# A change to a kernel

A Trainium2 kernel in raw Bass. Each change is traced through the code before it is run; then its result is given, and at the end why.

## The inputs

From the reference program:

~~~python
D_MODEL = 1024
BATCH = 1
SEQ = 2048
DEPTH = 1
CHUNK = 64
SSD_EXPAND = 2
SSD_INNER = SSD_EXPAND * D_MODEL
SSD_HEADDIM = 64
SSD_HEADS = SSD_INNER // SSD_HEADDIM
SSD_GROUPS = 4
SSD_STATE = 128
SSD_CONV = 4
SSD_CONV_DIM = SSD_INNER + 2 * SSD_GROUPS * SSD_STATE
DT_MIN = 0.001
DT_MAX = 0.1
SC_WIDTH = D_MODEL
SC_CONV = 3
N_BRANCHES = 2
_S0 = SSD_INNER
_S1 = _S0 + SSD_CONV_DIM
_S2 = _S1 + SSD_HEADS
_S3 = _S2 + SC_WIDTH
_S4 = _S3 + SC_WIDTH
_S5 = _S4 + SC_WIDTH
IN_DIM = _S5 + N_BRANCHES * D_MODEL
IN_SPLITS = (_S0, _S1, _S2, _S3, _S4, _S5)
N_EXPERTS = 32
TOP_K = 4
EXPERT_FF = D_MODEL
SWIGLU_LIMIT = 7.0
SWIGLU_ALPHA = 1.702
DN_ALPHA = (2.0 * DEPTH) ** 0.25
DN_BETA = (8.0 * DEPTH) ** -0.25
LN_EPS = 1e-5
RMS_EPS = 1e-5
N_ADA = 6
kernel_name = 'hybrid_ssd_shortconv_moe_deepnorm'
_drawn_inputs = setup_inputs
def setup_inputs(seed: int = 0) -> dict:
    key = jax.random.key(seed)
    ks = jax.random.split(key, 26)
    L, D = DEPTH, D_MODEL
    def nrm(k, shape, scale):
        return jax.random.normal(k, shape, jnp.float32) * scale
    dt0 = jnp.exp(jax.random.uniform(ks[7], (L, SSD_HEADS), jnp.float32,
                                     minval=math.log(DT_MIN), maxval=math.log(DT_MAX)))
    return {
        'x': nrm(ks[0], (BATCH, SEQ, D), 1.0),
        'c': nrm(ks[1], (BATCH, D), 1.0),
        'w_ada': nrm(ks[2], (L, D, N_ADA * D), D ** -0.5),
        'b_ada': nrm(ks[3], (L, N_ADA * D), 0.02),
        'w_in': nrm(ks[4], (L, D, IN_DIM), D ** -0.5),
        'conv_ssd_w': nrm(ks[5], (L, SSD_CONV, SSD_CONV_DIM), SSD_CONV ** -0.5),
        'conv_ssd_b': nrm(ks[6], (L, SSD_CONV_DIM), 0.02),
        'dt_bias': dt0 + jnp.log(-jnp.expm1(-dt0)),
        'a_log': jnp.log(jax.random.uniform(ks[8], (L, SSD_HEADS), jnp.float32, minval=1.0, maxval=16.0)),
        'd_skip': 1.0 + nrm(ks[9], (L, SSD_HEADS), 0.02),
        'ssd_norm_w': 1.0 + nrm(ks[10], (L, SSD_INNER), 0.02),
        'w_ssd_out': nrm(ks[11], (L, SSD_INNER, D), DN_BETA * SSD_INNER ** -0.5),
        'conv_short_w': nrm(ks[12], (L, SC_CONV, SC_WIDTH), SC_CONV ** -0.5),
        'w_short_out': nrm(ks[13], (L, SC_WIDTH, D), DN_BETA * SC_WIDTH ** -0.5),
        'b_gate': nrm(ks[14], (L, N_BRANCHES * D), 0.02),
        'w_o': nrm(ks[15], (L, D, D), DN_BETA * D ** -0.5),
        'ln1_g': 1.0 + nrm(ks[16], (L, D), 0.02),
        'ln1_b': nrm(ks[17], (L, D), 0.02),
        'w_router': nrm(ks[18], (L, D, N_EXPERTS), D ** -0.5),
        'b_router': nrm(ks[19], (L, N_EXPERTS), 0.01),
        'w_gu': nrm(ks[20], (L, N_EXPERTS, D, 2 * EXPERT_FF), D ** -0.5),
        'b_gu': nrm(ks[21], (L, N_EXPERTS, 2 * EXPERT_FF), 0.02),
        'w_down': nrm(ks[22], (L, N_EXPERTS, EXPERT_FF, D), DN_BETA * EXPERT_FF ** -0.5),
        'b_down': nrm(ks[23], (L, N_EXPERTS, D), 0.02),
        'ln2_g': 1.0 + nrm(ks[24], (L, D), 0.02),
        'ln2_b': nrm(ks[25], (L, D), 0.02),
    }
def setup_inputs(seed=0):
    import zlib
    import numpy as np
    out = dict(_drawn_inputs(seed))
    spreads = {}
    factors = {'conv_ssd_b': 8.0,
     'd_skip': 25.625,
     'ssd_norm_w': 24.592,
     'b_gate': 8.0,
     'b_router': 4.356,
     'b_gu': 8.0,
     'b_down': 8.0,
     'ln2_g': 8.285,
     'ln2_b': 8.033}
    for name, (base, spread) in spreads.items():
        noise = np.random.default_rng([zlib.crc32(name.encode()), seed]).standard_normal(out[name].shape)
        drawn = base * np.exp(spread * noise) if base else spread * noise
        out[name] = __import__('jax').numpy.asarray(drawn.astype(out[name].dtype))
    for name, factor in factors.items():
        out[name] = (out[name] * factor).astype(out[name].dtype)
    return out
~~~

## The kernel

This version passes the check below. Parts that the changes do not touch are left out, as marked.

~~~python
import math
from contextlib import ExitStack
import concourse.bass as bass
from concourse import mybir
F32 = mybir.dt.float32
F32R = mybir.dt.float32r
I32 = mybir.dt.int32
F16 = mybir.dt.float16
U32 = mybir.dt.uint32
ALU = mybir.AluOpType
ACT = mybir.ActivationFunctionType
AX = mybir.AxisListType
P = 128
D = 1024
SEQ = 2048
KD = D // P
TT = SEQ // P
INNER = 2 * D
HEADS = 32
HD = 64
# ... lines 21 to 23 left out
CONV = 4
SCONV = 3
EXPERTS = 32
TOPK = 4
FF = D
# ... lines 29 to 31 left out
DN_ALPHA = 2.0 ** 0.25
EPS = 1e-5
BANK = 512
# ... lines 35 to 45 left out
MOE_TILES = SEQ * TOPK // P + EXPERTS
# ... lines 47 to 50 left out
ADA_G1, ADA_SH2, ADA_SC2, ADA_G2 = range(4)
# ... lines 52 to 55 left out
def wait(eng, sem, value):
    if isinstance(value, int) and value <= 0:
        return
    eng.wait_ge(sem, value)
def apart(eng, S):
    eng.sem_inc(S.passed, 1)
# ... lines 62 to 85 left out
        self.eng, self.sem, self.n, self.k = eng, sem, 0, 0
# ... lines 87 to 95 left out
    def sb(name, shape, dt=F32):
        return ctx.enter_context(nc.sbuf_tensor(f"{phase}_{name}", shape, dt))
# ... lines 98 to 106 left out
class Rows:
    GROUP = 4
    W = GROUP * BANK
# ... lines 110 to 113 left out
        sb, ps = stack(ctx, nc, "mod")
# ... lines 115 to 126 left out
    def store(self, pool, S, g):
        pool.wait_ge(self.row_added, g)
        for j in range(self.GROUP):
            b = (g - 1) * self.GROUP + j
            apart(pool, S)
            pool.dma_start(S.ada_d[0:1, b * BANK:(b + 1) * BANK], self.strip(self.bias[g - 1], j)).then_inc(self.row_out, 16)
        pool.wait_ge(self.row_out, 16 * self.GROUP * g)
def steps_of(pe, M, h_hi, h_lo, cols, ks=range(KD)):
# ... lines 135 to 140 left out
def project_bank(pe, S, w_hi, w_lo, h_hi, h_lo, b, ks=range(KD)):
    cols = slice(b * BANK, (b + 1) * BANK)
# ... lines 143 to 146 left out
def front(nc, A, S, sem, sems, M, h_hi, h_lo):
    with ExitStack() as ctx:
        sb, ps = stack(ctx, nc, "nin")
        R = 4
        GROUP = 4
        W = GROUP * BANK
# ... lines 153 to 163 left out
        mv = [sb(f"mv{i}", [P, 2]) for i in range(R)]
        sd = [sb(f"sd{i}", [P, 1]) for i in range(R)]
        rs = [sb(f"rs{i}", [P, 1]) for i in range(R)]
# ... lines 167 to 169 left out
        KH = KD // 2
        psT = [ps(f"t{i}", [P, KH, P]) for i in range(2)]
        psC = S.psP0[:, 3 * BANK:3 * BANK + BANK // P * GROUP].rearrange("p (m j) -> p m j", j=GROUP)
        x_in = sems("nin_x", R)
        small_in, col_in, consts, silu_done, first_kept, turned, biased, table, bias_in, bias_zero, plus_one, dt_rounded, dt_split = (
# ... lines 175 to 177 left out
        halves, stats, sqrt_done, inverse, normed, transposed, modulated, rounded, split = (
            sem(f"nin_{n}") for n in ("halves", "stats", "sqrt", "inverse", "normed", "transposed", "modulated", "rounded", "split"))
        def chunks_with(t):
            return range(PARTS + 2 * t, PARTS + 2 * t + 2)
        with nc.Block() as block:
# ... lines 183 to 308 left out
            def _(act):
                def root(t):
# ... lines 311 to 347 left out
            def _(dve):
# ... lines 349 to 363 left out
                def low(t):
                    dve.wait_ge(rounded, t + 1)
                    cols = slice(t * P, (t + 1) * P)
# ... lines 367 to 379 left out
                shift, scale = slice(SH1, SH1 + KD), slice(SC1, SC1 + KD)
# ... lines 381 to 401 left out
def decay(nc, A, S, sem, sems, M, h_hi, h_lo):
    with ExitStack() as ctx:
        sb, ps = stack(ctx, nc, "dec")
        W = TT * HEADS
# ... lines 406 to 412 left out
        zero = sb("zero", [P, W])
# ... lines 414 to 419 left out
        dt_done, link, exp_a, exp_v, ln_u, la_ready, sums, turned, copied, tail = (
# ... lines 421 to 497 left out
        sb, _ = stack(ctx, nc, "prj")
# ... lines 499 to 520 left out
        S.yo, S.late = S.kept("y", [P, 2, BANK]), S.kept("late", [P, 3, BANK])
        scan_tiles(nc, A, S, sem, sems, h_hi, h_lo, w_hi, w_lo, gb, w_split, done, load_w, round_w, split_w)
def whole_tiles(nc, A, S, sem, sems, h_hi, h_lo, w_hi, w_lo, gb, params, w_split, done, load_w, round_w, split_w):
    with ExitStack() as ctx:
        sb, ps = stack(ctx, nc, "prj")
# ... lines 526 to 533 left out
        stored = sems("prj_stored", 2)
        filled, act_out, act_part, drained, link = (
            sem("prj_filled"), sem("prj_act_out"), sem("prj_act_part"), sem("prj_drained"), sem("prj_link"))
        zero = sb("zero", [P, D])
# ... lines 538 to 556 left out
        with nc.Block() as block:
# ... lines 558 to 599 left out
            def _(act):
# ... lines 601 to 606 left out
                def xbc(n, i, s):
                    ahead(n, s)
                    wait(act, stored[s], 8 * (ROW_XBC + i - s))
                    act.activation(ob[s][:], psP[s][:], ACT.Identity, bias=cb[:, bass.ds(i, 1)],
                                   scale=cw[:, bass.ds(i * CONV + CONV - 1, 1)]).then_inc(act_part, 1)
                    act.wait_ge(drained, n + 1)
                    act.activation(ob[s][:], ob[s][:], ACT.Silu).then_inc(act_out, 1)
                def z(n, i, s):
                    ahead(n, s)
                    act.wait_ge(stored[s], 8 * (Z_STORED + i - s))
                    if isinstance(i, int) and i == N_Z - 1:
                        for b in range(TB):
                            cols = slice(b * BANK, (b + 1) * BANK)
# ... lines 620 to 689 left out
            def _(pool):
                def store(m, s):
                    apart(pool, S)
                    pool.dma_start(S.rows_d[bass.ds(m * P, P), :], ob[s][:]).then_inc(stored[s], 16)
                def xbc(n, i, s):
                    pool.wait_ge(act_out, n + 1)
                    store(ROW_XBC + i, s)
                def z(n, i, s):
                    if isinstance(i, int) and i == N_Z - 1:
                        return
                    pool.wait_ge(act_out, n + (1 - 2 * N_SC))
                    store(ROW_Z + i, s)
                def short(n, i, s, part):
                    if part == 1:
                        pool.wait_ge(link, i * SCONV + (N_XBC * (CONV - 2) + SCONV))
# ... lines 705 to 714 stand in the diff
        GT = HG * HD // P
        UNITS = GROUPS * TT
        TB = SEQ // BANK
# ... lines 718 to 734 left out
        yo = [S.yo[:, i, :].rearrange("p (a t) -> p a t", a=GT) for i in range(2)]
# ... lines 736 to 739 left out
        psB = ps("b", [P, BANK])
# ... lines 741 to 772 left out
        with nc.Block() as block:
            @block.sync
            def _(sp):
                def load_x(u):
                    g, c = place(u)
                    s, cols = u % 2, slice(c * P, (c + 1) * P)
# ... lines 779 to 827 left out
            def _(pe):
# ... lines 829 to 854 left out
                def back(u):
# ... lines 856 to 862 left out
                    for h in range(HG):
                        rows, cols = slice(h % 2 * HD, (h % 2 + 1) * HD), slice(h // 2 * P, (h // 2 + 1) * P)
# ... lines 865 to 887 left out
            def _(act):
# ... lines 889 to 910 left out
                def keep_gate(B):
                    if not is_q(B):
# ... lines 913 to 915 left out
                        gate = n // 3 * 2 + n % 3
# ... lines 917 to 1011 left out
def branches(nc, A, S, sem, sems):
    with ExitStack() as ctx:
        sb, ps = stack(ctx, nc, "brn")
# ... lines 1015 to 1031 left out
        ta, stored = S.ta, S.mixin_out
# ... lines 1033 to 1035 left out
        psB = [ps(f"b{i}", [P, BANK]) for i in range(2)]
# ... lines 1037 to 1039 left out
        nw_in, rounded, low, summed, w_rounded, w_split, item_used, unit_done, ss_done, root_done, rstd_ready, part_a, \
            part_b, scaled, combined, gates_on = (sem(f"brn_{n}") for n in (
# ... lines 1042 to 1050 left out
        with nc.Block() as block:
# ... lines 1052 to 1112 left out
            def _(pool):
                def store(u, n, s, tb):
                    pool.wait_ge(combined, u + 1)
                    apart(pool, S)
                    pool.dma_start(S.mixin_d[bass.ds(n * P, P), tb * BANK:(tb + 1) * BANK], ta[s][:]).then_inc(stored[s], 16)
# ... lines 1118 to 1249 left out
def mix_out(nc, A, S, sem, sems):
    with ExitStack() as ctx:
        sb, ps = stack(ctx, nc, "mix")
        wo_hi = sb("wo_hi", [P, KD, D], F32R)
        wo_lo = sb("wo_lo", [P, KD, D], F32R)
        lg = sb("ln_g", [P, D])
        lb = sb("ln_b", [P, D])
# ... lines 1257 to 1259 left out
        def pair(name, shape, dt=F32):
            return [sb(f"{name}{i}", shape, dt) for i in range(2)]
        mt, mt_hi, mt_lo = S.m, pair("m_hi", [P, KD, P], F32R), pair("m_lo", [P, KD, P], F32R)
        R = 4
        C = 4
        def ring(name, shape, dt=F32):
            return [sb(f"{name}{i}", shape, dt) for i in range(R)]
# ... lines 1267 to 1272 stand in the diff
        psM = [ps(f"m{i}", [P, D]) for i in range(2)]
        KH = KD // 2
        psT = [ps(f"t{i}", [P, KH, P]) for i in range(2)]
        psL = ps("logits", [P, BANK])
        psR = ps("rank", [P, TT * EXPERTS])
        iota_e = sb("iota_e", [P, EXPERTS])
        idx, idxf = sb("idx", [P, 8], U32), sb("idxf", [P, TOPK])
        strict, ones = sb("strict", [P, P], F16), sb("ones", [P, P], F16)
        past = [sb(f"past{i}", [P, EXPERTS], F16) for i in range(C)]
# ... lines 1282 to 1288 stand in the diff
        CHOICE = 6
        m_rounded, m_split, mixed, gated, summed, halves, stats, root1, inv1, centred1, x1_ready, halves2, stats2, \
            root2, inv2, centred2, h_ready, turned, h_kept, routed, logits = (sem(f"mix_{n}") for n in (
                "m_rounded", "m_split", "mixed", "gated", "summed", "halves", "stats", "root1", "inv1", "centred1",
                "x1", "halves2", "stats2", "root2", "inv2", "centred2", "h", "turned", "h_kept", "routed", "logits"))
        with nc.Block() as block:
            @block.sync
            def _(sp):
# ... lines 1297 to 1318 left out
                for t in range(2, TT):
                    if t == TT - BANK // P:
                        for part in S.mixin_out:
                            sp.wait_ge(part, 16 * (D // P * SEQ // BANK // 2 - 1))
# ... lines 1323 to 1328 left out
            def _(pool):
                pool.iota(iota_e[:], [[1, EXPERTS]], base=0, channel_multiplier=0, allow_small_or_imprecise_dtypes=True).then_inc(made, 1)
                pool.memset(ones[:], 1.0).then_inc(made, 1)
                pool.memset(past[0][:], 0.0).then_inc(made, 1)
                pool.wait_ge(made, 3)
                pool.affine_select(out=strict[:], in_=ones[:], pattern=[[1, P]], compare_op=ALU.is_gt, fill=0.0,
# ... lines 1335 to 1350 stand in the diff
                def round_m(t):
                    act.wait_ge(t_in[t % 2], 16 * (t // 2 + 1))
                    wait(act, mixed, 2 * (t - 1))
                    act.copy(mt_hi[t % 2][:], mt[t % 2][:]).then_inc(m_rounded, 1)
                def first_root(t):
                    act.wait_ge(stats, t + 1)
                    act.activation(sd[t % R][:], mv[t % R][:, 1:2], ACT.Sqrt, bias=S.eps[:]).then_inc(root1, 1)
# ... lines 1358 to 1363 stand in the diff
                        act.wait_ge(turned, 2 * t + half + 1)
                        act.copy(hT[t % 2][:, half * KH:(half + 1) * KH, :], psT[half][:]).then_inc(h_kept, 1)
                round_m(0)
                for k in range(KD):
                    act.wait_ge(wo_in[k % NWO], 16 * (k // NWO + 1))
                    act.copy(wo_hi[:, k, :], wo[k % NWO][:]).then_inc(wo_rounded, 1)
                for t in range(TT + 2):
# ... lines 1371 to 1373 left out
                        first_root(t - 1)
                    if t >= 2:
# ... lines 1376 to 1381 stand in the diff
                    s, cols = t % 2, slice(half * BANK, (half + 1) * BANK)
                    for n, (x, w) in enumerate(((mt_hi, wo_hi), (mt_hi, wo_lo), (mt_lo, wo_hi))):
                        last = pe.matmul(psM[s][:, cols], x[s][:, k, :], w[:, k, cols], start=(k == 0 and n == 0),
# ... lines 1385 to 1416 left out
                def rank(q):
                    cols = slice(q * EXPERTS, (q + 1) * EXPERTS)
# ... lines 1419 to 1424 left out
                def count():
# ... lines 1426 to 1445 left out
            def _(dve):
# ... lines 1447 to 1449 left out
                def residual(t):
# ... lines 1451 to 1455 left out
                    for part in range(parts):
                        cols = slice(part * D // parts, (part + 1) * D // parts)
# ... lines 1458 to 1462 left out
                def first_moments(t):
                    s = t % R
                    for half in range(2):
                        dve.wait_ge(summed, t + 1 + (half if t == TT - 1 else 0))
                        dve.bn_stats(st[s][:, half, :], r[:, half * BANK:(half + 1) * BANK]).then_inc(halves, 1)
                def first_centre(t):
                    s = t % R
                    dve.wait_ge(halves, 2 * (t + 1))
                    apart(dve, S)
                    dve.bn_aggr(mv[s][:], st[s][:]).then_inc(stats, 1)
                    dve.wait_ge(stats, t + 1)
                    dve.scalar_tensor_tensor(out=r[:], in0=r[:], scalar=mv[s][:, 0:1], in1=lg[:], op0=ALU.subtract,
                                             op1=ALU.mult).then_inc(centred1, 1)
                def first_scale(t):
                    s = t % R
                    dve.wait_ge(root1, t + 1)
# ... lines 1479 to 1485 stand in the diff
                    s = t % R
                    dve.wait_ge(x1_ready, t + 1)
                    for half in range(2):
                        dve.bn_stats(st2[s][:, half, :], x1[s][:, half * BANK:(half + 1) * BANK]).then_inc(halves2, 1)
                def second_centre(t):
# ... lines 1491 to 1495 left out
                    wait(dve, h_out[s], 16 * (t // R))
                    wait(dve, turned, 2 * (t - R + 1))
# ... lines 1498 to 1586 left out
def route(nc, A, S, sem, sems):
    with ExitStack() as ctx:
        sb, ps = stack(ctx, nc, "rt")
# ... lines 1590 to 1621 left out
        iotas, link, negated, exped, dense_ready, owned, owners, tabled, flagged, rowed, token_picks, listed = (
# ... lines 1623 to 1625 left out
        with nc.Block() as block:
            @block.gpsimd
            def _(pool):
# ... lines 1629 to 1632 left out
                pool.iota(spare[:], [[1, 1]], base=SEQ, channel_multiplier=1, allow_small_or_imprecise_dtypes=True).then_inc(iotas, 1)
            @block.tensor
            def _(pe):
                pe.wait_ge(owned, 1)
                pe.matmul(psE[:, 0:P], te_wide[:], S.ident[:], start=True, stop=True).then_inc(owners, 1)
                for j in range(J):
                    pe.wait_ge(token_picks, j // TOPK + 1)
                    pe.wait_ge(rowed, j // (J // G) + 1)
                    last = pe.matmul(psK[:, 0:MOE_COLS], pick_row[:, j, :], pick_col[:, j, :], start=j == 0, stop=j == J - 1)
# ... lines 1642 to 1647 stand in the diff
                for c, dst in enumerate(S.w_gu):
                    sp.dma_start(dst[:], A["w_gu_t"][bass.ds(own * GU_ROWS + c * P, P), :]).then_inc(S.gu_in[c], 16)
                sp.wait_ge(dense_ready, 1)
                apart(sp, S)
                sp.dma_start(S.dense_d.rearrange("(t p e) o -> p t (e o)", p=P, e=E),
                             S.dense[:].rearrange("p (t e) -> p t e", e=E)).then_inc(S.dense_out, 16)
            @block.scalar
            def _(act):
                act.wait_ge(negated, 1)
                for t in range(TT):
                    act.activation(grown[:, t, :], S.logits[:, t * E:(t + 1) * E], ACT.Exp, bias=least[:, t:t + 1]).then_inc(exped, 1)
# ... lines 1659 to 1664 left out
            def _(dve):
# ... lines 1666 to 1716 left out
                W = J // G
# ... lines 1718 to 1750 left out
def experts(nc, A, S, sem, sems):
    with ExitStack() as ctx:
        sb, ps = stack(ctx, nc, "moe")
        F2 = 2 * FF
        KF = FF // P
# ... lines 1756 to 1760 left out
        w_gu = S.w_gu
        w_dn = [sb(f"w_dn{k}", [P, CHUNK * U]) for k in range(DL)]
        b_gu, xs, rows, home_i = S.b_gu, S.xs, S.rows, S.home_i
# ... lines 1764 to 1777 stand in the diff
                sem(f"moe_{n}") for n in (
                    "bgu_in", "picked", "gu_hi", "gu_lo", "dn_hi", "dn_lo", "gu_used",
                    "dn_used", "h_turned", "h_hi", "h_lo", "g_added", "u_added", "u_cut", "gated",
                    "sig", "act", "a_turned", "a_hi", "a_lo", "rows_kept"))
        LEAD = 6
        AHEAD = 3
        def tiles(eng, step):
            count = eng.value_load(S.tiles[0:1, 0:1], min_val=SEQ * TOPK // P, max_val=MOE_TILES)
            def at(r, lag, fn, *more):
                if isinstance(r, int) and r < lag:
# ... lines 1788 to 1799 left out
        with nc.Block() as block:
            @block.gpsimd
            def _(pool):
                def fetch_tokens(i):
# ... lines 1804 to 1808 left out
                    pool.indirect_dma_start(xs[:], None, S.h2_d, bass.IndirectOffsetOnAxis(ap=tok_i[:], axis=0)).then_inc(x_in, 16)
                def store(i):
# ... lines 1811 to 1818 stand in the diff
                def fetch_prob(i):
                    wait(pool, rows_kept, i)
                    wait(pool, prob_in, 16 * i)
                    if isinstance(i, int) and i == 0:
                        pool.wait_ge(S.dense_out, 16)
# ... lines 1824 to 1827 left out
                    pool.indirect_dma_start(prob[:], None, S.dense_d, bass.IndirectOffsetOnAxis(ap=prob_i[:], axis=0)).then_inc(prob_in, 16)
                def step(at):
                    at(4, store)
                    at(3, fetch_prob)
                    at(0, fetch_tokens)
                count = tiles(pool, step)
# ... lines 1834 to 1955 left out
            def _(dve):
# ... lines 1957 to 1961 left out
                def gu_ahead(i):
                    if isinstance(i, int) and i == 0:
                        for n in range(AHEAD):
                            gu_unit(i, n)
                def gu_unit(i, n):
                    dve.wait_ge(gu_hi, GU * i + n + 1)
                    dve.tensor_tensor(w_lo[n % NB][:], raw(w_gu, n), w_hi[n % NB][:].bitcast(F32), ALU.subtract).then_inc(gu_lo, 1)
                def dn(i, units):
                    for n in units:
                        b = (GU + n) % NB
                        dve.wait_ge(dn_hi, DN * i + n + 1)
                        dve.tensor_tensor(w_lo[b][:], raw(w_dn, n), w_hi[b][:].bitcast(F32), ALU.subtract).then_inc(dn_lo, 1)
# ... lines 1974 to 1979 stand in the diff
                    dve.tensor_tensor(up[:], psG[:, FF:F2], b_gu[:, FF:F2], ALU.add).then_inc(u_added, 1)
                def gate_up(i):
                    dve.wait_ge(u_added, i + 1)
                    dve.tensor_scalar(up[:], up[:], LIMIT + 1.0, 1.0 - LIMIT, ALU.min, ALU.max).then_inc(u_cut, 1)
                    dve.wait_ge(u_cut, i + 1)
                    dve.wait_ge(g_added, i + 1)
                    dve.scalar_tensor_tensor(out=up[:], in0=gate[:], scalar=LIMIT, in1=up[:], op0=ALU.min, op1=ALU.mult).then_inc(gated, 1)
                def activate(i):
                    dve.wait_ge(sig_done, i + 1)
                    dve.wait_ge(gated, i + 1)
                    dve.scalar_tensor_tensor(out=up[:], in0=gate[:], scalar=SIG_AT_LIMIT, in1=up[:], op0=ALU.min, op1=ALU.mult).then_inc(act_ready, 1)
# ... lines 1991 to 2014 left out
            def _(sp):
# ... lines 2016 to 2037 left out
                def fetch_bias_gu(i):
                    fetch(i, [(b_gu, lambda e: S.b_gu_d[bass.ds(e, 1), :].to_broadcast([P, F2]), bgu_in, u_added, i)])
# ... lines 2040 to 2043 left out
                count = tiles(sp, step)
                for landed, past in ((gu_in, 16), (dn_in, 0), ([bgu_in], 16)):
                    for part in landed:
                        sp.wait_ge(part, 16 * count + past)
# ... lines 2048 to 2129 stand in the diff
                    for c in range(D // BANK):
                        cols = slice(c * BANK, (c + 1) * BANK)
                        pe.matmul(psB[t % B][:, cols], d_part[:, t * P:(t + 1) * P], b_part[:, cols], start=False, stop=True).then_inc(added, 1)
            @block.scalar
            def _(act):
# ... lines 2135 to 2163 stand in the diff
                        dve.bn_stats(st[s][:, half, :], psB[t % B][:, half * BANK:(half + 1) * BANK]).then_inc(halves, 1)
# ... lines 2165 to 2198 stand in the diff
        def sem(name):
            in_use.append(nc.alloc_semaphore(name=name))
            return in_use[-1]
# ... lines 2202 to 2205 left out
        def sems(name, n):
            return [sem(f"{name}{i}") for i in range(n)]
        def dram(name, shape, dt=F32):
            return nc.dram_tensor(name, shape, dt).ap()
        S = Shared()
        S.passed = nc.alloc_semaphore(name="passed")
        S.ada_d = dram("ada_scratch", (1, 4 * D))
        S.rows_d = dram("rows_scratch", (N_ROWS * P, SEQ))
# ... lines 2214 to 2220 stand in the diff
        S.dense_d = dram("dense_scratch", (SEQ * EXPERTS, 1))
        sb, _ = stack(top, nc, "keep")
        S.ident = sb("ident", [P, P])
        S.tri = sb("tri", [P, P])
        S.ones = sb("ones", [P, P])
        S.eps = sb("eps", [P, 1])
        S.bank_stores, S.y_stores = N_LATE * SEQ // BANK // 3, GROUPS * TT // 2
        S.y_out, S.bank_out, S.brn_w_in = ([nc.alloc_semaphore(name=f"{name}{i}") for i in range(n)]
                                           for name, n in (("y_out", 2), ("bank_out", 3), ("brn_w", 3)))
# ... lines 2230 to 2233 left out
        S.prj_w = kept("w0", [P, KD, P])
        S.brn_w, S.w0 = [S.prj_w], []
# ... lines 2236 to 2238 left out
        S.w_hi0, S.w_lo0 = S.w0
        with ExitStack() as ctx:
# ... lines 2241 to 2247 left out
            with ExitStack() as hctx:
# ... lines 2249 to 2256 left out
                S.psP0 = ps("p0", [P, SEQ])
                first_sbuf = hctx.enter_context(ExitStack())
                S.heads = first_sbuf.enter_context(nc.sbuf_tensor("first_heads", [HEADS, SEQ], F32, side="right"))
# ... lines 2260 to 2263 left out
                with ExitStack() as dctx:
                    M = Rows(dctx, nc, S, sem)
                    front(nc, A, S, sem, sems, M, h_hi, h_lo)
                    decay(nc, A, S, sem, sems, M, h_hi, h_lo)
# ... lines 2268 to 2276 stand in the diff
        S.expert = sb("expert", [P, MOE_COLS], I32)
        S.fresh = sb("fresh", [P, MOE_COLS], I32)
        S.tiles = sb("tiles", [P, 3], I32)
        with ExitStack() as mctx:
            sb, _ = stack(mctx, nc, "mix")
            S.wo, S.m = [sb(f"wo{i}", [P, D]) for i in range(4)], [sb(f"m{i}", [P, KD, P]) for i in range(2)]
            S.ta, S.mixin_out = [sb(f"out{i}", [P, BANK]) for i in range(2)], sems("brn_stored", 2)
            S.last_out = sem("brn_last_stored")
            S.wo_in, S.m_in = sems("mix_wo", 4), sems("mix_in", 2)
            in_use.extend(S.y_out + S.bank_out + S.brn_w_in)
            branches(nc, A, S, sem, sems)
# ... lines 2288 to 2293 stand in the diff
        S.spent = in_use[:]
# ... lines 2295 to 2304 stand in the diff
        combine(nc, A, S, sem, sems, out)
        in_use.append(S.passed)
        release_semaphores()
def layouts(i):
# ... lines 2309 to 2318 left out
    def col_tiles(w, width=P):
        rows, n = w.shape
# ... lines 2321 to 2358 left out
    arrays, A = {}, {}
# ... lines 2360 to 2362 left out
        A[name] = nc.dram_tensor(f"in_{name}", a.shape, mybir.dt.from_np(a.dtype), kind="ExternalInput").ap()
# ... lines 2364 to 2367 left out
~~~

## The check

Each version is built for the chip and then run in the instruction-level simulator with its race detector on. The run must end, and the outputs must be finite and agree with the reference within bounds. A version can fail by a data race, a semaphore race, a deadlock, NaN or inf, wrong values, a read of memory that it has not written, or a refusal by the build. The simulator fills memory that was never written with NaN and refuses most reads of bytes that still belong to an earlier tile. The race detector takes semaphore waits and drains, with what follows from them, as order. Queue order serves between TensorE's matmuls and transposes, except in the row-tile case below; on another engine it does not order a compute instruction's write after an earlier compute instruction's read, whatever the distance. It also counts as data races, when nothing orders them, two engines on one PSUM bank and 32-partition quadrant, reads included; two matmuls from different row tiles of one tiling mode into one bank and quadrant; and two Pool instructions in which different Q7 cores both read or both write the same 16 partitions, the cores being counted from each operand's start partition. A wait on an engine's compute instruction covers its earlier compute instructions. Most reads of SBUF or PSUM bytes last written under another tensor's name are refused, padding included.

## Change 1, to the kernel above

~~~diff
--- before.py
+++ after.py
@@ -705,10 +705,9 @@
                         store(ROW_Q + i, s)
                 pool.memset(zero[:], 0.0).then_inc(zeroed, 1)
                 pool.wait_ge(zeroed, 1)
-                for t in range(TT + 1):
-                    pool.dma_start(S.sum_d[t * P:(t + 1) * P, :], zero[:]).then_inc(filled, 16)
+                pool.dma_start(S.sum_d[SEQ:SEQ + P, :], zero[:]).then_inc(filled, 16)
                 kinds(pool, xbc, z, short)
-                pool.wait_ge(filled, 16 * (TT + 1))
+                pool.wait_ge(filled, 16)
 def scan_tiles(nc, A, S, sem, sems, h_hi, h_lo, w_hi, w_lo, gb, w_split, done, load_w, round_w, split_w):
     with ExitStack() as ctx:
         sb, ps = stack(ctx, nc, "ssd")
@@ -1267,6 +1266,7 @@
         wr = sb("w_router", [P, KD, EXPERTS])
         br = sb("b_router", [P, EXPERTS])
         xt, r, x1, xn = ring("x", [P, D]), sb("r", [P, D]), ring("x1", [P, D]), ring("xn", [P, D])
+        ax = pair("ax", [P, D])
         st, mv, sd, rs = ring("st", [P, 2, 6]), ring("mv", [P, 2]), ring("sd", [P, 1]), ring("rs", [P, 1])
         st2, mv2, sd2, rs2 = ring("st2", [P, 2, 6]), ring("mv2", [P, 2]), ring("sd2", [P, 1]), ring("rs2", [P, 1])
         hT = [wo[i][:].rearrange("p (k t) -> p k t", k=KD) for i in range(2)]
@@ -1282,7 +1282,8 @@
         ranks = sb("ranks", [P, TOPK, EXPERTS])
         par_in, wo_rounded, wo_split = (sem(f"mix_{n}") for n in ("params", "wo_rounded", "wo_split"))
         wo_in, t_in = S.wo_in, S.m_in
-        x1_out, h_out = sems("mix_x1_out", R), sems("mix_h_out", R)
+        ax_out, h_out = sems("mix_ax_out", 2), sems("mix_h_out", R)
+        x1_scaled = sem("mix_x1_scaled")
         x_in = sems("mix_x_in", R)
         made, choice, ranked, weighed, rank_kept, counted = (sem(f"mix_{n}") for n in (
             "made", "choice", "ranked", "weighed", "rank_kept", "counted"))
@@ -1335,16 +1336,17 @@
                                    base=0, channel_multiplier=-1).then_inc(made, 1)
                 def store(t):
                     s = t % R
-                    pool.wait_ge(x1_ready, t + 1)
+                    pool.wait_ge(x1_scaled, t + 1)
                     apart(pool, S)
-                    pool.dma_start(S.x1_d[t * P:(t + 1) * P, :], x1[s][:]).then_inc(x1_out[s], 16)
+                    pool.dma_start(S.sum_d[t * P:(t + 1) * P, :], ax[t % 2][:]).then_inc(ax_out[t % 2], 16)
                     pool.wait_ge(h_ready, t + 1)
                     apart(pool, S)
                     pool.dma_start(S.h2_d[t * P:(t + 1) * P, :], xn[s][:]).then_inc(h_out[s], 16)
                 for t in range(TT):
                     store(t)
+                for s in range(2):
+                    pool.wait_ge(ax_out[s], 16 * TT // 2)
                 for s in range(R):
-                    pool.wait_ge(x1_out[s], 16 * TT // R)
                     pool.wait_ge(h_out[s], 16 * TT // R)
             @block.scalar
             def _(act):
@@ -1358,6 +1360,10 @@
                 def second_root(t):
                     act.wait_ge(stats2, t + 1)
                     act.activation(sd2[t % R][:], mv2[t % R][:, 1:2], ACT.Sqrt, bias=S.eps[:]).then_inc(root2, 1)
+                def scale_x1(t):
+                    act.wait_ge(x1_ready, t + 1)
+                    wait(act, ax_out[t % 2], 16 * (t // 2))
+                    act.activation(ax[t % 2][:], x1[t % R][:], ACT.Identity, scale=DN_ALPHA).then_inc(x1_scaled, 1)
                 def keep_h(t):
                     wait(act, routed, t - 1)
                     for half in range(2):
@@ -1376,6 +1382,7 @@
                         keep_h(t - 2)
                     if 1 <= t <= TT:
                         second_root(t - 1)
+                        scale_x1(t - 1)
             @block.tensor
             def _(pe):
                 def mix_step(t, half, k):
@@ -1479,7 +1486,7 @@
                     dve.reciprocal(rs[s][:], sd[s][:]).then_inc(inv1, 1)
                     dve.wait_ge(inv1, t + 1)
                     dve.wait_ge(centred1, t + 1)
-                    wait(dve, x1_out[s], 16 * (t // R))
+                    wait(dve, x1_scaled, t - R + 1)
                     dve.scalar_tensor_tensor(out=x1[s][:], in0=r[:], scalar=rs[s][:], in1=lb[:], op0=ALU.mult,
                                              op1=ALU.add).then_inc(x1_ready, 1)
                 def second_moments(t):
@@ -1642,6 +1649,7 @@
                 last.then_inc(listed, 1)
             @block.sync
             def _(sp):
+                sp.dma_start(S.g2[:], S.ada_d[0, ADA_G2 * D:(ADA_G2 + 1) * D].partition_broadcast(P)).then_inc(S.g2_in, 16)
                 sp.wait_ge(tabled, 1)
                 apart(sp, S)
                 own = sp.value_load(S.expert[0:1, 0:1], min_val=0, max_val=E - 1)
@@ -1764,14 +1772,14 @@
         w_hi, w_lo = ([sb(f"{n}{i}", [P, U], F32R) for i in range(NB)] for n in ("w_hi", "w_lo"))
         hT_hi, hT_lo = sb("hT_hi", [P, KD, P], F32R), sb("hT_lo", [P, KD, P], F32R)
         aT_hi, aT_lo = sb("aT_hi", [P, KF, P], F32R), sb("aT_lo", [P, KF, P], F32R)
-        gate, up = sb("gate", [P, FF]), sb("up", [P, FF])
         tok_i = sb("tok_i", [P, 1], I32)
         psG = ps("gu", [P, F2])
         psD = ps("down", [P, D])
         psT = ps("t", [P, KD, P])
         prob_i, prob = sb("prob_i", [P, 1], I32), sb("prob", [P, 1])
+        gate, up = sb("gate", [P, FF]), sb("up", [P, FF])
         prob_at, prob_in = sem("moe_prob_at"), sem("moe_prob")
-        x_in, stored, homed = sem("moe_x"), S.stored, sem("moe_homed")
+        x_in, stored, homed, rows_gated = sem("moe_x"), S.stored, sem("moe_homed"), sem("moe_rows_gated")
         gu_in, dn_in = S.gu_in, sems("moe_dn_in", DL)
         bgu_in, picked, gu_hi, gu_lo, dn_hi, dn_lo, gu_used, dn_used, h_turned, \
             h_hi, h_lo, g_added, u_added, u_cut, gated, sig_done, act_ready, a_turned, a_hi, a_lo, rows_kept = (
@@ -1811,8 +1819,12 @@
                     wait(pool, stored, 16 * i)
                     apart(pool, S)
                     pool.tensor_copy(home_i[:], S.slot_home[:, bass.ds(i, 1)]).then_inc(homed, 1)
+                    if isinstance(i, int) and i == 0:
+                        pool.wait_ge(S.g2_in, 16)
+                    pool.wait_ge(rows_kept, i + 1)
+                    pool.tensor_tensor(rows[:], rows[:], S.g2[:], ALU.mult).then_inc(rows_gated, 1)
                     pool.wait_ge(homed, i + 1)
-                    pool.wait_ge(rows_kept, i + 1)
+                    pool.wait_ge(rows_gated, i + 1)
                     apart(pool, S)
                     pool.indirect_dma_start(S.sum_d, bass.IndirectOffsetOnAxis(ap=home_i[:], axis=0), rows[:], None,
                                             compute_op=ALU.add).then_inc(stored, 16)
@@ -1974,6 +1986,8 @@
                 def add_bias(i):
                     dve.wait_ge(gu_used, GU * (i + 1))
                     dve.wait_ge(bgu_in, 16 * (i + 1))
+                    if isinstance(i, int) and i == 0:
+                        dve.wait_ge(S.dense_out, 16)
                     wait(dve, act_ready, i)
                     dve.tensor_tensor(gate[:], psG[:, 0:FF], b_gu[:, 0:FF], ALU.add).then_inc(g_added, 1)
                     wait(dve, a_turned, i)
@@ -2048,82 +2062,88 @@
                         apart(sp, S)
                 sp.wait_ge(gu_lo, GU * count)
                 apart(sp, S)
-                for t in range(TT):
-                    sp.dma_start(S.rows_of(t), S.x1_d[t * P:(t + 1) * P, :]).then_inc(S.x1_in[t // 4], 16)
-                sp.wait_ge(u_added, count)
+                sp.wait_ge(S.dense_out, 16)
                 apart(sp, S)
-                sp.dma_start(b_gu[:, 0:D], S.ada_d[0, ADA_G2 * D:(ADA_G2 + 1) * D].partition_broadcast(P)).then_inc(S.last_in, 16)
-                sp.dma_start(b_gu[:, D:F2], A["ln2_g"][0].partition_broadcast(P)).then_inc(S.last_in, 16)
-                sp.wait_ge(x_in, 16 * count + 32)
-                apart(sp, S)
-                sp.dma_start(xs[:], A["ln2_b"][0].partition_broadcast(P)).then_inc(S.last_in, 16)
+                for i in range(3):
+                    sp.dma_start(S.dense3[:, :, i, :], S.dense_d.rearrange("(t p e) o -> p t (e o)", p=P, e=EXPERTS)).then_inc(S.dense_in, 16)
+                for i in range(3):
+                    sp.dma_start(S.b_dn[i * EXPERTS:(i + 1) * EXPERTS, :], A["b_down"]).then_inc(S.bdn_in, 16)
+                sp.dma_start(S.last_g, A["ln2_g"][0].partition_broadcast(P)).then_inc(S.last_in, 16)
+                sp.dma_start(S.last_b, A["ln2_b"][0].partition_broadcast(P)).then_inc(S.last_in, 16)
 def combine(nc, A, S, sem, sems, out):
     with ExitStack() as ctx:
         sb, ps = stack(ctx, nc, "fin")
         R = 6
         Y = 4
         B = 4
+        LAST = TT - 1
         def ring(name, n, shape, dt=F32):
             return [sb(f"{name}{i}", shape, dt) for i in range(n)]
         acc, yo = ring("acc", R, [P, D]), ring("y", Y, [P, D])
         st, mv, sd, rs = (ring(n, Y, w) for n, w in (("st", [P, 2, 6]), ("mv", [P, 2]), ("sd", [P, 1]), ("rs", [P, 1])))
-        g2, lg, lb = S.b_gu[:, 0:D], S.b_gu[:, D:2 * D], S.xs[:]
+        g2, lg, lb, b_dn = S.g2, S.last_g, S.last_b, S.b_dn
         E3 = 3 * EXPERTS
-        b_dn = sb("b_dn", [E3, D])
         b_part = sb("b_part", [E3, D], F32R)
         b_high = sb("b_high", [E3, D], F32R)
-        dense3 = sb("dense3", [P, TT, 3, EXPERTS])
         d_part = sb("d_part", [E3, SEQ], F32R)
         d_high = sb("d_high", [E3, SEQ], F32R)
-        alpha = sb("alpha", [P, P])
         sums = ps("sums", [P, B * D])
         psT = sums[0:E3, 2 * D:2 * D + SEQ]
         psB = [sums[:, i * D:(i + 1) * D] for i in range(B)]
-        bdn_in, alpha_ready, bdn_gated, copied, bdn_high, bdn_ready, turned, dense_high, dense_ready, taken, gated, added, \
-            halves, stats, root, inverse, centred, ready = (sem(f"fin_{n}") for n in (
-                "b_dn", "alpha", "b_dn_gated", "copied", "b_dn_high", "b_dn_ready", "turned", "dense_high", "dense_ready",
-                "taken", "gated", "added", "halves", "stats", "root", "inverse", "centred", "ready"))
+        bdn_gated, bdn_high, bdn_ready, turned, dense_high, dense_ready, taken, added, \
+            halves, stats, root, inverse, centred, scaled, ready, last_ready = (sem(f"fin_{n}") for n in (
+                "b_dn_gated", "b_dn_high", "b_dn_ready", "turned", "dense_high", "dense_ready",
+                "taken", "added", "halves", "stats", "root", "inverse", "centred", "scaled", "ready", "last_ready"))
         row_in, stored = sems("fin_rows", R), sems("fin_stored", Y)
         with nc.Block() as block:
             @block.gpsimd
             def _(pool):
-                pool.wait_ge(S.last_in, 48)
-                for t in range(TT):
-                    pool.wait_ge(row_in[t % R], 16 * (t // R + 1))
-                    pool.tensor_tensor(acc[t % R][:], acc[t % R][:], g2, ALU.mult).then_inc(gated, 1)
+                pool.wait_ge(S.last_in, 32)
+                for t in range(LAST):
+                    pool.wait_ge(scaled, t + 1)
+                    pool.tensor_tensor(yo[t % Y][:], yo[t % Y][:], lb, ALU.add).then_inc(ready, 1)
             @block.sync
             def _(sp):
                 def load_acc(t):
                     wait(sp, taken, t - R + 1)
                     apart(sp, S)
                     sp.dma_start(acc[t % R][:], S.sum_d[t * P:(t + 1) * P, :]).then_inc(row_in[t % R], 16)
-                for i in range(3):
-                    sp.dma_start(b_dn[i * EXPERTS:(i + 1) * EXPERTS, :], A["b_down"]).then_inc(bdn_in, 16)
+                def store(t):
+                    if t < LAST:
+                        sp.wait_ge(ready, t + 1)
+                    else:
+                        sp.wait_ge(last_ready, 1)
+                    apart(sp, S)
+                    sp.dma_start(out[t * P:(t + 1) * P, :], yo[t % Y][:]).then_inc(stored[t % Y], 16)
                 count = sp.value_load(S.tiles[0:1, 0:1], min_val=SEQ * TOPK // P, max_val=MOE_TILES)
                 sp.wait_ge(S.stored, 16 * count)
                 apart(sp, S)
+                for t in range(R):
+                    load_acc(t)
                 for t in range(TT):
-                    load_acc(t)
+                    if t + R < TT:
+                        load_acc(t + R)
+                    store(t)
+                for s in range(Y):
+                    sp.wait_ge(stored[s], 16 * TT // Y)
+                    apart(sp, S)
             @block.tensor
             def _(pe):
-                pe.wait_ge(copied, 3)
+                def rows_of(t):
+                    pe.wait_ge(row_in[t % R], 16 * (t // R + 1))
+                    for c in range(D // BANK):
+                        cols = slice(c * BANK, (c + 1) * BANK)
+                        last = pe.matmul(psB[t % B][:, cols], S.ident[:], acc[t % R][:, cols], start=True, stop=False)
+                    last.then_inc(taken, 1)
+                pe.wait_ge(S.dense_in, 48)
                 for t in range(TT):
-                    last = pe.transpose(psT[:, t * P:(t + 1) * P], dense3[:, t, :, :].rearrange("p a e -> p (a e)"), S.ident[:])
+                    last = pe.transpose(psT[:, t * P:(t + 1) * P], S.dense3[:, t, :, :].rearrange("p a e -> p (a e)"), S.ident[:])
                 last.then_inc(turned, 1)
-                pe.wait_ge(alpha_ready, 1)
                 for t in range(TT):
                     if t == 2:
                         pe.wait_ge(dense_ready, 2)
-                    wait(pe, ready, t - B + 1)
-                    pe.wait_ge(S.x1_in[t // 4], 64)
-                    for c in range(D // BANK):
-                        cols = slice(c * BANK, (c + 1) * BANK)
-                        pe.matmul(psB[t % B][:, cols], alpha[:], S.rows_of(t)[:, cols], start=True, stop=False)
-                    pe.wait_ge(gated, t + 1)
-                    for c in range(D // BANK):
-                        cols = slice(c * BANK, (c + 1) * BANK)
-                        last = pe.matmul(psB[t % B][:, cols], S.ident[:], acc[t % R][:, cols], start=False, stop=False)
-                    last.then_inc(taken, 1)
+                    wait(pe, scaled, t - B + 1)
+                    rows_of(t)
                     if t == 0:
                         pe.wait_ge(dense_ready, 2)
                         pe.wait_ge(bdn_ready, 3)
@@ -2135,29 +2155,27 @@
                 def take_root(t):
                     act.wait_ge(stats, t + 1)
                     act.activation(sd[t % Y][:], mv[t % Y][:, 1:2], ACT.Sqrt, bias=S.eps[:]).then_inc(root, 1)
-                def store(t):
-                    act.wait_ge(ready, t + 1)
-                    apart(act, S)
-                    act.dma_start(out[t * P:(t + 1) * P, :], yo[t % Y][:]).then_inc(stored[t % Y], 16)
+                def scale(t):
+                    act.wait_ge(centred, t + 1)
+                    act.wait_ge(inverse, t + 1)
+                    wait(act, stored[t % Y], 16 * (t // Y))
+                    act.activation(yo[t % Y][:], psB[t % B], ACT.Identity, scale=rs[t % Y][:, 0:1]).then_inc(scaled, 1)
+                act.wait_ge(bdn_gated, 1)
+                act.copy(b_high[:], b_dn).then_inc(bdn_high, 1)
                 act.wait_ge(turned, 1)
                 act.copy(d_high[:], psT).then_inc(dense_high, 1)
-                act.wait_ge(bdn_gated, 1)
-                act.copy(b_high[:], b_dn[:]).then_inc(bdn_high, 1)
-                act.wait_ge(dense_high, 1)
-                act.copy(d_part[0:2 * EXPERTS, :], d_high[0:2 * EXPERTS, :].bitcast(F32)).then_inc(dense_ready, 1)
                 act.wait_ge(bdn_high, 1)
                 act.copy(b_part[0:EXPERTS, :], b_high[0:EXPERTS, :].bitcast(F32)).then_inc(bdn_ready, 1)
                 act.copy(b_part[2 * EXPERTS:E3, :], b_high[2 * EXPERTS:E3, :].bitcast(F32)).then_inc(bdn_ready, 1)
-                for t in range(TT + 3):
-                    if t < TT:
-                        take_root(t)
-                    if t >= 3:
-                        store(t - 3)
-                for s in range(Y):
-                    act.wait_ge(stored[s], 16 * TT // Y)
+                act.wait_ge(dense_high, 1)
+                act.copy(d_part[0:2 * EXPERTS, :], d_high[0:2 * EXPERTS, :].bitcast(F32)).then_inc(dense_ready, 1)
+                for t in range(TT):
+                    take_root(t)
+                    if t > 0:
+                        scale(t - 1)
             @block.vector
             def _(dve):
-                def blend(t):
+                def moments(t):
                     s = t % Y
                     for half in range(2):
                         dve.wait_ge(added, 2 * t + half + 1)
@@ -2165,34 +2183,34 @@
                     dve.wait_ge(halves, 2 * (t + 1))
                     apart(dve, S)
                     dve.bn_aggr(mv[s][:], st[s][:]).then_inc(stats, 1)
-                def finish(t):
-                    s = t % Y
+                def invert(t):
                     dve.wait_ge(root, t + 1)
-                    dve.reciprocal(rs[s][:], sd[s][:]).then_inc(inverse, 1)
-                    dve.scalar_tensor_tensor(out=psB[t % B], in0=psB[t % B], scalar=mv[s][:, 0:1], in1=lg, op0=ALU.subtract,
+                    dve.reciprocal(rs[t % Y][:], sd[t % Y][:]).then_inc(inverse, 1)
+                def centre(t):
+                    dve.wait_ge(stats, t + 1)
+                    dve.scalar_tensor_tensor(out=psB[t % B], in0=psB[t % B], scalar=mv[t % Y][:, 0:1], in1=lg, op0=ALU.subtract,
                                              op1=ALU.mult).then_inc(centred, 1)
-                    dve.wait_ge(centred, t + 1)
-                    dve.wait_ge(inverse, t + 1)
-                    wait(dve, stored[s], 16 * (t // Y))
-                    dve.scalar_tensor_tensor(out=yo[s][:], in0=psB[t % B], scalar=rs[s][:], in1=lb, op0=ALU.mult,
-                                             op1=ALU.add).then_inc(ready, 1)
-                for i in range(3):
-                    dve.tensor_copy(dense3[:, :, i, :], S.dense[:].rearrange("p (t e) -> p t e", e=EXPERTS)).then_inc(copied, 1)
-                dve.tensor_scalar(alpha[:], S.ident[:], DN_ALPHA, None, ALU.mult).then_inc(alpha_ready, 1)
-                dve.wait_ge(bdn_in, 48)
-                dve.wait_ge(S.last_in, 48)
-                dve.tensor_tensor(b_dn[:], b_dn[:], g2[0:E3, :], ALU.mult).then_inc(bdn_gated, 1)
+                dve.wait_ge(S.bdn_in, 48)
+                dve.wait_ge(S.g2_in, 16)
+                dve.tensor_tensor(b_dn, b_dn, g2[0:E3, :], ALU.mult).then_inc(bdn_gated, 1)
                 low, mid = slice(2 * EXPERTS, E3), slice(EXPERTS, 2 * EXPERTS)
-                dve.wait_ge(dense_high, 1)
-                dve.tensor_tensor(d_part[low, :], psT[low, :], d_high[low, :].bitcast(F32), ALU.subtract).then_inc(dense_ready, 1)
                 dve.wait_ge(bdn_high, 1)
                 dve.wait_ge(bdn_gated, 1)
                 dve.tensor_tensor(b_part[mid, :], b_dn[mid, :], b_high[mid, :].bitcast(F32), ALU.subtract).then_inc(bdn_ready, 1)
-                for t in range(TT + 1):
-                    if t < TT:
-                        blend(t)
+                dve.wait_ge(dense_high, 1)
+                dve.tensor_tensor(d_part[low, :], psT[low, :], d_high[low, :].bitcast(F32), ALU.subtract).then_inc(dense_ready, 1)
+                dve.wait_ge(S.last_in, 32)
+                for t in range(TT):
+                    moments(t)
                     if t > 0:
-                        finish(t - 1)
+                        invert(t - 1)
+                    centre(t)
+                invert(LAST)
+                dve.wait_ge(inverse, TT)
+                dve.wait_ge(centred, TT)
+                wait(dve, stored[LAST % Y], 16 * (LAST // Y))
+                dve.scalar_tensor_tensor(out=yo[LAST % Y][:], in0=psB[LAST % B], scalar=rs[LAST % Y][:], in1=lb, op0=ALU.mult,
+                                         op1=ALU.add).then_inc(last_ready, 1)
 def build(nc, A, out):
     with ExitStack() as top:
         in_use = []
@@ -2214,7 +2232,6 @@
         S.sums_d = dram("sums_scratch", (1, TT * HEADS * P))
         S.y_d = dram("y_scratch", (INNER, SEQ))
         S.mixin_d = dram("mixin_scratch", (D, SEQ))
-        S.x1_d = dram("x1_scratch", (SEQ, D))
         S.h2_d = dram("h2_scratch", (SEQ, D))
         S.b_gu_d = dram("b_gu_scratch", (EXPERTS, 2 * FF))
         S.sum_d = dram("sum_scratch", (SEQ + P, D))
@@ -2268,9 +2285,6 @@
                 project(nc, A, S, sem, sems, h_hi, h_lo, first_psum, first_sbuf)
         release_semaphores()
         sb, _ = stack(top, nc, "keep")
-        S.probs = sb("probs", [P, TT * TOPK])
-        S.logits = sb("logits", [P, TT * EXPERTS])
-        S.dense = S.logits
         S.slot_token = sb("slot_token", [P, MOE_COLS], I32)
         S.slot_home = sb("slot_home", [P, MOE_COLS], I32)
         S.slot_prob = sb("slot_prob", [P, MOE_COLS], I32)
@@ -2288,6 +2302,8 @@
             across.close()
             def routed(name, shape, dt=F32):
                 return routing.enter_context(nc.sbuf_tensor(f"route_{name}", shape, dt, side="right"))
+            S.logits = routed("logits", [P, TT * EXPERTS])
+            S.dense = S.logits
             S.hot, S.chosen = routed("hot", [P, TT, TOPK, EXPERTS], F16), routed("chosen", [P, TT, EXPERTS], F16)
             S.top, S.rank, S.count = routed("top", [P, TT, 8]), routed("rank", [P, TT * TOPK]), routed("count", [P, EXPERTS])
             mix_out(nc, A, S, sem, sems)
@@ -2295,10 +2311,13 @@
         in_use.clear()
         sb, _ = stack(top, nc, "keep")
         S.w_gu = [sb(f"w_gu{c}", [P, D * 2 * FF // GU_ROWS]) for c in range(GU_ROWS // P)]
-        S.gu_in, S.x1_in = sems("gu_in", len(S.w_gu)), sems("x1_in", len(S.w_gu))
+        S.gu_in = sems("gu_in", len(S.w_gu))
         S.b_gu, S.xs, S.rows, S.home_i = sb("b_gu", [P, 2 * FF]), sb("xs", [P, D]), sb("rows", [P, D]), sb("home_i", [P, 1], I32)
-        S.dense_out, S.stored, S.last_in = sem("dense_out"), sem("moe_stored"), sem("last_in")
-        S.rows_of = lambda t: S.w_gu[t // 4][:, t % 4 * D:(t % 4 + 1) * D]
+        S.g2 = sb("g2", [P, D])
+        S.dense_out, S.stored, S.g2_in, S.dense_in, S.bdn_in, S.last_in = (
+            sem(n) for n in ("dense_out", "moe_stored", "g2_in", "dense_in", "b_dn_in", "last_in"))
+        S.dense3 = S.w_gu[0][:, 0:TT * 3 * EXPERTS].rearrange("p (t a e) -> p t a e", t=TT, a=3)
+        S.last_g, S.last_b, S.b_dn = S.w_gu[1][:, 0:D], S.w_gu[1][:, D:2 * D], S.w_gu[2][0:3 * EXPERTS, 0:D]
         route(nc, A, S, sem, sems)
         routing.close()
         experts(nc, A, S, sem, sems)
~~~

### Trace

1. Hunks in order.
 - whole_tiles pool: zero-fill of `S.sum_d` cut to rows 2048..2175; `filled` ends at 16.
 - mix_out: new `ax` pair (8 KiB), `ax_out` x2, `x1_scaled`. Pool stores `ax` into `sum_d`, act gains `scale_x1`, and the DVE write of `x1` waits `x1_scaled`.
 - route sync: `S.g2` loaded, `g2_in`.
 - experts: `gate, up` allocated last. Pool multiplies `rows` by `S.g2` (`rows_gated`). DVE waits `dense_out` before tile 0's `gate`. The SP tail loads `dense3`, `b_dn`, `last_g`, `last_b` into `w_gu` views.
 - combine: alpha matmul gone, final scale on act, `lb` added on Pool, stores on SP, last tile finished on DVE.
 - build: `x1_d` and `probs` gone, `logits` moved to the right side, new views and semaphores.

2. Arithmetic. Before: alpha*x1 + g2*(sum of expert rows) + g2*(dense@b_down). After: `sum_d` starts as DN_ALPHA*x1, each scatter adds rows*g2, and combine adds dense@(b_down*g2). The two are equal. `rows` is multiplied once per tile, after `rows_kept` i+1 and before the scatter. Spare rows 2048..2175 are still zeroed, so every row read-modify-written has a writer.

3. Could a scatter meet an unfinished `ax` store? Pool ends mix_out with `pool.wait_ge(ax_out[s], 16 * TT // 2)` = 128, eight stores per slot. The same queue issues the scatters later, so they are ordered.

4. `ax` ring. t=0,1 need no wait. t=2 waits `ax_out[0]` >= 16 (store 0), t=9 waits `ax_out[1]` >= 64 (stores 1,3,5,7), t=15 waits 112. Act therefore never overwrites a slot being read, and one DMA at a time uses each semaphore.

5. `x1[s]` reuse with R=4. DVE at t=4 waits `x1_scaled` >= 1, meaning act has read tile 0; at t=15 it waits 12. Pool no longer reads `x1`. The DVE's own reads of tile t-4 are not covered by `x1_out` either before or after. Act's `second_root(t-4)` waits `stats2` and precedes `scale_x1(t-4)`, which orders the moments. The second-centre lines are partly left out, so no fault can be drawn from them.

6. Deadlock in mix? Act `scale_x1(t-1)` needs store(t-3), which needs `h_ready` for tile t-4, whose `root2` act gave in an earlier trip. `x1_scaled` t-3 comes from act trip t-3, before `first_root(t)` in trip t+1, on which DVE already depends. No cycle shows in the printed lines.

7. `S.g2` is loaded at the start of route with no wait. Its bytes belonged to mix buffers. Pool's mix DMAs are waited at its end, and blocks lie between. Combine previously began with unguarded `b_dn` loads of the same kind, but that alone settles nothing; the block boundary is what orders this, and its code is not printed. Readers wait `g2_in` 16: Pool at tile 0, DVE in combine.

8. `S.logits` is now first on the right side after `across.close()`, so it is topmost: 16*32*4 = 2048 bytes. Its DMA to `dense_d` may still run after `routing.close()`. Which experts buffer can reach it? Only the last one on the left, `up` (4 KiB). `add_bias(0)` waits `S.dense_out` before the first `gate` write, and `up` is written after it.

9. Pool `rows` multiply: both inputs and the output are SBUF fp32 at partition 0, which is legal. The scatter waits `rows_gated` i+1. The writer of `rows` is left out; the scatter's `stored` increment comes after the multiply, so a writer waiting on `stored` is covered.

10. SP tail in experts. The writes into `w_gu[0..2]` follow `gu_in` 16*count+16 and `gu_lo` GU*count, the point at which all four `w_gu` were overwritten before; each `gu_lo` also follows its `gu_hi`. `rows_of` spanned 4 tensors x 4096 columns; `dense3` uses 16*3*32 = 1536, `last_g/last_b` 2048, `b_dn` 96 rows x 1024. All fit, under the name `w_gu`. `dense_out` is waited before `dense_d` is read.

11. Waits removed there: `u_added` count guarded writes to `b_gu`, which no longer occur. `x_in` 16*count+32 guarded `xs`, likewise no longer overwritten. Could surplus gathers now be unwaited when `moe_x` is released? Pool's `count = tiles(pool, step)` is followed by left-out lines, and a count kept there points to tail waits, but they are not printed. No fault is visible.

12. Combine setup. `psT` covers banks 4-7, `psB[0]` and `psB[1]` banks 0-3. PE waits `dense_in` 48 before transposing. Act copies after `turned`; DVE reads `psT` after `dense_high`. PE enters bank 4 at t=2 only after `dense_ready` 2. DVE gates `b_dn`, act rounds it, DVE subtracts; PE waits `bdn_ready` 3. Partition ranges match at 0, 32 and 64.

13. PSUM ring: PE at t=4 waits `scaled` 1 and at t=15 waits 12. Act `scale(t-4)` itself waited `centred`, so DVE's accesses are covered. No two engines share a bank: halves lie in separate banks, and `centre(t)` follows both `added` increments through `halves` and `stats`.

14. The removed in-loop wait on `centred`: does bn_aggr(t) overwrite `mv[t%4]` against `centre(t-4)`'s scalar read? For t=4, moments(4) waits `added` 9. PE tile 4 waited `scaled` 1, and scale(0) waited `centred` 1. Closed. `take_root(t-4)` precedes that scale on act, and the wait covers it. `st`: `centre` waits `stats`, so the old read is past.

15. `rs[0]` rewritten by invert(4): `root` 5 follows scale(2) and therefore scale(0). `sd[0]` rewritten by take_root(4): scale(2) already waited `inverse` 3. Both hold for t=15 too.

16. `yo`: act scale(4) waits `stored[0]` 16; Pool adds after `scaled` 5; SP stores after `ready` 5. The last tile on DVE waits `inverse` 16, `centred` 16 and `stored[3]` 48 (tiles 3, 7, 11). `store(15)` waits `last_ready`. The tail waits 64 per slot, four stores each.

17. SP cycle? At t=0 load_acc(6) waits `taken` 1, reachable from rows 0. At t=9 load_acc(15) waits `taken` 10; rows_of(9) needs `scaled` 6, and scale(5) needs store(1), issued long before. No deadlock. Each `acc` reuse waits the identity matmul that read it.

18. Space: mix grows 8 KiB less about 256 bytes, experts by roughly 1.75 KiB net, combine shrinks in its own buffers. The totals need left-out lines and cannot be formed.

19. No fault was found. The riskiest new access is the DVE rewrite of `mv` without its `centred` wait, closed by `wait(pe, scaled, t - B + 1)` with act's `wait_ge(centred, t + 1)`. What remains is SBUF space in mix and the unseen Pool tail. The forecast is that the version should pass.

Verdict before the run: it passes the check (chance of passing: 77 in 100).

### Result

The version passed the check. It also gave the right result on a Trainium2 chip.

## Why change 1 passed

A near version failed with a semaphore race:

~~~text
SemaphoreRace: DVE (I-22883) increments semaphore 143:fin_ready from 15 to 16 and is not ordered after SP (I-22461)'s wait for it >= 13, which can be met by Pool (I-22362) (incremented it to 13) and also by this update: on hardware the wait may pass after either.
~~~

From that version to this one:

~~~diff
--- before.py
+++ after.py
@@ -2092,7 +2092,7 @@
         psB = [sums[:, i * D:(i + 1) * D] for i in range(B)]
         bdn_gated, bdn_high, bdn_ready, turned, dense_high, dense_ready, taken, added, \
-            halves, stats, root, inverse, centred, scaled, ready = (sem(f"fin_{n}") for n in (
+            halves, stats, root, inverse, centred, scaled, ready, last_ready = (sem(f"fin_{n}") for n in (
                 "b_dn_gated", "b_dn_high", "b_dn_ready", "turned", "dense_high", "dense_ready",
-                "taken", "added", "halves", "stats", "root", "inverse", "centred", "scaled", "ready"))
+                "taken", "added", "halves", "stats", "root", "inverse", "centred", "scaled", "ready", "last_ready"))
         row_in, stored = sems("fin_rows", R), sems("fin_stored", Y)
         with nc.Block() as block:
@@ -2110,5 +2110,8 @@
                     sp.dma_start(acc[t % R][:], S.sum_d[t * P:(t + 1) * P, :]).then_inc(row_in[t % R], 16)
                 def store(t):
-                    sp.wait_ge(ready, t + 1)
+                    if t < LAST:
+                        sp.wait_ge(ready, t + 1)
+                    else:
+                        sp.wait_ge(last_ready, 1)
                     apart(sp, S)
                     sp.dma_start(out[t * P:(t + 1) * P, :], yo[t % Y][:]).then_inc(stored[t % Y], 16)
@@ -2208,5 +2211,5 @@
                 wait(dve, stored[LAST % Y], 16 * (LAST // Y))
                 dve.scalar_tensor_tensor(out=yo[LAST % Y][:], in0=psB[LAST % B], scalar=rs[LAST % Y][:], in1=lb, op0=ALU.mult,
-                                         op1=ALU.add).then_inc(ready, 1)
+                                         op1=ALU.add).then_inc(last_ready, 1)
 def build(nc, A, out):
     with ExitStack() as top:
~~~

The place easiest to break is the handover of finished `yo` tiles to SP. Pool finishes tiles 0 to 14 (`ready`, 15 increments), while DVE finishes tile 15.

In the near version DVE also incremented `ready`, and SP's `store(t)` waited `ready` >= t + 1 for all 16 tiles. DVE's final instruction waits `inverse` 16, `centred` 16 and `stored[3]` >= 48. The last of these needs the store of tile 11, so it places DVE after SP's wait for >= 12. Nothing places it after SP's wait for >= 13, nor after Pool's later increments. The message names that pair: DVE's increment "from 15 to 16" against SP's "wait for it >= 13", met by Pool or by DVE. If DVE came early, its increment could stand in for Pool's add of `lb` on tile 12, and SP would store an unfinished `yo[0]`. That outcome on a chip is not run.

Here DVE increments `last_ready`, and SP takes `sp.wait_ge(last_ready, 1)` for `LAST`. Then `ready` has one incrementing engine, and its largest wait is 15. `last_ready` has one increment and one wait. The deciding rule comes from the message and the stated check: a wait must not be one that an increment it did not count can also meet, when that increment is ordered neither after the wait nor after the increments that the wait counted.

The trace in hindsight. The forecast was right.

Step 16 held the needed facts: "stored[3] 48 (tiles 3, 7, 11)" and "`store(15)` waits `last_ready`". It did not ask why tile 15 has its own semaphore, and step 19 named the `mv` rewrite as the riskiest access instead. That rewrite is indeed closed, by the `scaled` and `centred` waits.

Steps 5, 7, 9, 11 and 18 rested partly on left-out lines. The pass settles for the check the `g2` load, the unseen Pool tail and the SBUF space; the correct chip run agrees with it.

To carry over. When a pipeline's last item moves to another engine, list every increment of the completion semaphore by engine, and check that the new engine's increment is ordered after each earlier wait it could satisfy, or after the increments that this wait counts. A wait on an older slot's store (tile 11 here) does not cover the waits for tiles 12 to 14.
